# A change to a kernel

A Trainium2 kernel in raw Bass. Each change is traced through the code before it is run; then its result is given, and at the end why.

## The inputs

From the reference program:

~~~python
D_MODEL = 2048
BATCH = 1
SEQ = 256
DEPTH = 1
MIX_WIDTH = D_MODEL
DIFF_WIDTH = MIX_WIDTH // 2
MLA_WIDTH = MIX_WIDTH - DIFF_WIDTH
DH_DIFF = 64
DV_DIFF = 2 * DH_DIFF
H_DIFF = DIFF_WIDTH // DV_DIFF
QK_NOPE = 128
QK_ROPE = 64
QK_HEAD = QK_NOPE + QK_ROPE
V_MLA = 128
H_MLA = MLA_WIDTH // V_MLA
Q_LORA = 512
KV_LORA = 256
ROPE_THETA = 10000.0
D_FF = ((8 * D_MODEL + 3 * 256 - 1) // (3 * 256)) * 256
REL_BUCKETS = 32
REL_MAX_DIST = 128
Q_BLOCK = 128
EPS = 1e-6
Q_DIFF_COLS = H_DIFF * 2 * DH_DIFF
K_DIFF_COLS = H_DIFF * 2 * DH_DIFF
V_DIFF_COLS = H_DIFF * DV_DIFF
IN_COLS = Q_DIFF_COLS + K_DIFF_COLS + V_DIFF_COLS + Q_LORA + KV_LORA + QK_ROPE
MIX_WIDTH_2 = D_MODEL
GROUP_WIDTH = MIX_WIDTH_2 // 4
HEAD_DIM = 128
N_HEADS_PER_MIXER = GROUP_WIDTH // HEAD_DIM
CHUNK = 128
SHORT_CONV = 3
CONFORMER_CONV = 31
POOL_WINDOWS = (2, 4, 8, 16)
POOL_GROUP = GROUP_WIDTH // len(POOL_WINDOWS)
D_FF_2 = ((8 * D_MODEL // 3 + 255) // 256) * 256
PLE_DIM = 256
def setup_inputs(seed=0):
    out = dict(first_inputs(seed))
    for name, value in second_inputs(seed + 1).items():
        if name != "x":
            out[name + "_2"] = value
    return out
def setup_inputs(seed=0):
    import zlib
    import numpy as np
    out = dict(_drawn_inputs(seed))
    spreads = {}
    factors = {'g_norm1': 8.0,
     'g_q_diff': 8.0,
     'g_k_diff': 8.0,
     'lambda_vecs': 8.0,
     'g_subln': 24.021,
     'g_q_a': 8.0,
     'g_kv_a': 8.0,
     'g_q_mla': 8.0,
     'g_k_mla': 8.0,
     'g_norm2': 7.48,
     'sgu_ln_g_2': 49.6,
     'sgu_ln_b_2': 200.0,
     'sgu_b_2': 37.192,
     'cf_conv_b_2': 86.373,
     'cf_ln_g_2': 200.0,
     'cf_ln_b_2': 200.0,
     'norm_ple_g_2': 200.0,
     'norm_mix_g_2': 5.242,
     'pool_w_2': 3.689,
     'pool_scale_2': 8.0,
     'norm_ffn_g_2': 8.0,
     'p_2': 8.0,
     'w_ple_gate_2': 8.0,
     'w_ple_proj_2': 8.0}
    for name, (base, spread) in spreads.items():
        noise = np.random.default_rng([zlib.crc32(name.encode()), seed]).standard_normal(out[name].shape)
        drawn = base * np.exp(spread * noise) if base else spread * noise
        out[name] = __import__('jax').numpy.asarray(drawn.astype(out[name].dtype))
    for name, factor in factors.items():
        out[name] = (out[name] * factor).astype(out[name].dtype)
    return out
~~~

## The kernel

This version passes the check below. Parts that the changes do not touch are left out, as marked.

~~~python
import math
from contextlib import ExitStack
import concourse.bass as bass
import numpy as np
from concourse import mybir
F32 = mybir.dt.float32
F32R = mybir.dt.float32r
I32 = mybir.dt.int32
ALU = mybir.AluOpType
ACT = mybir.ActivationFunctionType
AX = mybir.AxisListType
P = 128
S = 256
TT = S // P
D = 2048
KT = D // P
NW = 512
PK = 2
UP = KT // PK
DFF = 5632
FFN_STEPS = DFF // NW
RAW, SPLIT = 6, 3
HEADS = 8
DH = 64
NOPE, ROPE, QK = 128, 64, 192
VW = 128
# ... lines 27 to 30 left out
QUARTERS = 4
# ... lines 32 to 38 left out
AHEAD = SPLIT
# ... lines 40 to 72 left out
FIRST, PIECES = stages()
LO_DVE = FIRST["ffn1"] + UP
LO_MIX, LO_POOL = FIRST["in2"] + 6, FIRST["ffn2"] + UP
# ... lines 76 to 87 left out
def in1_piece(p):
    if p < UP * IN1_QUARTERED:
        quarter, rest = p // (2 * IN1_QUARTERED), p % (2 * IN1_QUARTERED)
# ... lines 91 to 100 left out
LATE, LATE_TILES = 1, 4
# ... lines 102 to 106 left out
AUX = {"cols": (8, 9, 10, 11, 15, 16), "cq": 12, "ckv": 14, "mix1": 17, "gate": 25, "gate2": 29, "h2": 33, "in2": 41, "conf": 49, "pool": 52, "pool_w": 54, "su": 60, "ffn2": 66, "p": 74, "ple": 75}
OPERANDS = {"h1": 0, "cq": 8, "ckv": 10, "mix1": 11, "h2": 19}
# ... lines 109 to 114 left out
def build(nc, io):
    with ExitStack() as ctx:
        def sem(name):
            return ctx.enter_context(nc.semaphore(name))
# ... lines 119 to 126 left out
        fm_hi = at("fm_hi", 68, [P, KT, S], F32R)
        fm_lo = at("fm_lo", 84, [P, KT, S], F32R)
        fm_t = at("fm_t", 84, [P, KT, S])
        gate = at("gate", 100, [P, D])
# ... lines 131 to 141 left out
        gain2 = at("gain2", 110.8125, [P, KT])
        shift2 = at("shift2", 110.875, [P, KT])
# ... lines 144 to 176 left out
        bias = at("bias", 201, [P, 2, TT, S])
        turn = at("turn", 205, [P, 4, TT, ROPE // 2 * 2])
        rope_t = at("rope_t", 174, [P, 2, HEADS * ROPE // 2])
        stage = at("stage", 189, [P, 4, PK * S])
# ... lines 181 to 187 left out
        evac2 = at("evac2", 197, [P, TT, NW])
# ... lines 189 to 210 left out
        emb_t = at("emb_t", 146, [P, 2, TT, NW])
        final_g = at("final_g", 100, [P, D])
        result = at("result", 154, [P, TT, D])
        ps = ctx.enter_context(nc.psum_tensor("ps", [P, 8, NW], F32))
        raw_landed = [sem(f"raw_landed{i}") for i in range(RAW)]
        hi_ready, lo_ready, pieces_used = sem("hi_ready"), sem("lo_ready"), sem("pieces_used")
        ada_landed = [sem(f"ada_landed{i}") for i in range(ADA)]
        ada_used, rows_ready, c_ready = sem("ada_used"), sem("rows_ready"), sem("c_ready")
        gated, h1_ready, lo_dve = sem("gated"), sem("h1_ready"), sem("lo_dve")
        unit_read, down_read = sem("unit_read"), sem("down_read")
        aux_filled, aux_drained = sem("aux_filled"), sem("aux_drained")
        stage_hi, stage_lo = sem("stage_hi"), sem("stage_lo")
        small_landed, x_landed, consts_ready = sem("small_landed"), sem("x_landed"), sem("consts_ready")
        gate_landed = sem("gate_landed")
        step = sem("step")
        sumsq_act, rstd_ready, y_scaled = sem("sumsq_act"), sem("rstd_ready"), sem("y_scaled")
        c_landed, c_tanh_ready = sem("c_landed"), sem("c_tanh_ready")
        lam_ready, lam_exp = sem("lam_ready"), sem("lam_exp")
        qkv_read, squares = sem("qkv_read"), sem("squares")
        lat_ready, qk_ready, mla_ready = sem("lat_ready"), sem("qk_ready"), sem("mla_ready")
        heads_turned, heads_copied, logits_done = sem("heads_turned"), sem("heads_copied"), sem("logits_done")
        maxes, exps_done, mix_ready = sem("maxes"), sem("exps_done"), sem("mix_ready")
        mix_turned, mix_copied, pv_done, pv_read = sem("mix_turned"), sem("mix_copied"), sem("pv_done"), sem("pv_read")
        bias_landed = [sem("bias_landed0"), sem("bias_landed1")]
        bias_used = sem("bias_used")
        tanh_done, hidden_ready, hidden_turned = sem("tanh_done"), sem("hidden_ready"), sem("hidden_turned")
        hid_hi_ready, hid_lo_ready = sem("hid_hi_ready"), sem("hid_lo_ready")
        out_landed = sem("out_landed")
        y_ready, sub_ready, sub_squared = sem("y_ready"), sem("sub_ready"), sem("sub_squared")
        pool_step, silu_step = sem("pool_step"), sem("silu_step")
        x_ready, x_cols, x_squared = sem("x_ready"), sem("x_cols"), sem("x_squared")
        block2_landed, sgu_masked, p_landed, final_landed = sem("block2_landed"), sem("sgu_masked"), sem("p_landed"), sem("final_landed")
        conf_ready, conf_padded, conf_centred = sem("conf_ready"), sem("conf_padded"), sem("conf_centred")
        sq_ready, conf_y, conf_silu = sem("sq_ready"), sem("conf_y"), sem("conf_silu")
        gelu_in, gelu_tanh, v_ready, su_ready = sem("gelu_in"), sem("gelu_tanh"), sem("v_ready"), sem("su_ready")
        short_ready, pooled_ready = sem("short_ready"), sem("pooled_ready")
        part_ready, part_hi, part_lo = sem("part_ready"), sem("part_hi"), sem("part_lo")
        tap_done, emb_tanh = sem("tap_done"), sem("emb_tanh")
        last_act, last_dve = sem("last_act"), sem("last_dve")
        block = ctx.enter_context(nc.Block())
        def sp_block2(sp, piece):
            def units(name, view, order):
                for n, u in enumerate(order):
                    for j in range(UP):
                        p = FIRST[name] + n * UP + j
                        if name == "in2" and (n, j) == (0, RAW):
                            sp.wait_ge(x_cols, 4)
                            for dst, key in ((sgu_g, "sgu_ln_g_2"), (sgu_b, "sgu_ln_b_2")):
                                sp.dma_start(dst[:, :], bass.AP(io[key].tensor, 0, [[0, P], [1, NW]])).then_inc(block2_landed, 16)
# ... lines 260 to 282 left out
        def sp_ffn(sp, piece, name, g_view, u_view, d_view, between=None):
            f = FIRST[name]
            for m in range(2 * UP):
                if m == RAW and between:
                    between()
                piece(f + m, (f + m) % RAW, (g_view, u_view)[m // UP], m % UP, 0)
            with sp.Fori(0, FFN_STEPS - 1) as i:
                for m in range(24):
                    p = i * 24 + f + 16 + m
                    slot = (f + 16 + m) % RAW
                    if m < 16:
                        piece(p, slot, (g_view, u_view)[m // UP], m % UP, i + 1)
# ... lines 295 to 307 left out
        def _(sp):
# ... lines 309 to 326 left out
            def bias_load(h):
                for t in range(TT):
                    src = bass.AP(io["rel_bias"].tensor, h * P * 2 * S + S - 1 - t * P, [[2 * S - 1, P], [1, S]])
                    sp.dma_start(bias[:, h % 2, t, :], src).then_inc(bias_landed[h % 2], 16)
# ... lines 331 to 340 left out
            sp.dma_start(gate[:, :], bass.AP(io["b_ada"].tensor, 2 * D, [[0, P], [1, D]])).then_inc(gate_landed, 16)
# ... lines 342 to 346 left out
        def act_block2(env, operand_hi, squares_x, operand_while):
            act, split, splits, split_body = env
            f, o = FIRST["in2"], FIRST["out2"]
            following = [f + AHEAD + LATE]
# ... lines 351 to 353 left out
            def z_unit(n):
                u = IN2_ORDER[n]
                act.wait_ge(pieces_used, f + UP * (n + 1))
                act.wait_ge(unit_read, N_OUT1 + n)
# ... lines 358 to 365 left out
                last.then_inc(unit_read, 1)
            def gelu(t):
                act.wait_ge(gelu_in, t + 1)
                act.activation(work[:, t, :], work[:, t, :], ACT.Tanh, scale=GELU_C * 0.044715).then_inc(gelu_tanh, 1)
# ... lines 370 to 377 left out
            for k in range(2):
                act.wait_ge(aux_filled, AUX["conf"] + k + 1)
                act.activation(padded[:, 2 * k:2 * k + 2, 30:30 + S],
                               ps[:, aux_bank(AUX["conf"] + k), :].rearrange("p (e t) -> p e t", e=2), ACT.Copy).then_inc(conf_padded, 1)
            act.wait_ge(conf_padded, 2)
            for b in range(4):
                act.activation(conv[:, b, :], padded[:, b, 0:S], ACT.Identity, scale=col_c[:, b:b + 1],
                               bias=col_b[:, 44 + b:45 + b]).then_inc(tap_done, 1)
# ... lines 386 to 388 left out
            for k in range(2):
                act.wait_ge(aux_filled, AUX["pool"] + k + 1)
                act.activation(pooled[:, 2 * k:2 * k + 2, :].rearrange("p k t -> p (k t)"), ps[:, aux_bank(AUX["pool"] + k), :], ACT.Copy)\
# ... lines 392 to 395 left out
            for k in range(2):
                act.wait_ge(aux_filled, AUX["pool_w"] + k + 1)
                for e in range(2):
                    g = 2 * k + e
                    last = act.activation(mix_part(3)[:, g, :], ps[:, aux_bank(AUX["pool_w"] + k), e * S:(e + 1) * S], ACT.Copy,
                                          scale=col_b[:, 48 + g:49 + g])
# ... lines 402 to 413 left out
            for k in range(2):
                act.wait_ge(aux_filled, AUX["su"] + k + 1)
                act.activation(mix_part(0)[:, 2 * k:2 * k + 2, :].rearrange("p k t -> p (k t)"), ps[:, aux_bank(AUX["su"] + k), :], ACT.Copy,
                               scale=0.5).then_inc(part_hi, 1)
# ... lines 418 to 424 left out
            act.activation(mix_part(1), part[:, 0, :, :], ACT.Copy).then_inc(part_hi, 1)
            his(o + 11)
            act.wait_ge(conf_y, 1)
            for b in range(4):
                last = act.activation(part[:, 1, b, :], conv[:, b, :], ACT.Tanh, scale=col_half[:, b:b + 1], bias=col_half[:, 4 + b:5 + b])
# ... lines 430 to 432 left out
            act.activation(mix_part(2), part[:, 1, :, :], ACT.Copy, scale=0.5).then_inc(part_hi, 1)
            his(o + 2 * UP + AHEAD)
            operand_while(FIRST["out2"], UP, 4, AUX["ffn2"], col_b[:, 0:16], ahead=True)
            operand_hi(p_hi, unit_gain, 1, AUX["p"])
            act_ffn(env, "ffn2", FFN_STEPS, operand_while)
            splits(FIRST["ple_p"] + AHEAD, FIRST["ple_g"] + AHEAD)
            g = FIRST["ple_g"]
            for u in range(4):
                splits(g + UP * u + AHEAD, g + UP * (u + 1) + AHEAD)
                act.wait_ge(pieces_used, g + UP * (u + 1))
                if u >= 2:
                    act.wait_ge(x_cols, 12 + u - 1)
                for t in range(TT):
                    last = act.activation(emb_t[:, u % 2, t, :], ps[:, 2 * ((35 + u) % 2) + t, :], ACT.Tanh, scale=x_half[:, t:t + 1])
# ... lines 447 to 451 left out
            act.activation(result[:, 0, 0:1024], result[:, 0, 0:1024], ACT.Copy, scale=x_rstd[:, 0:1]).then_inc(last_act, 1)
        def act_ffn(env, name, done, operand_while):
            act, split, splits, split_body = env
            f = FIRST[name]
            def gate_tanh(j, used):
                act.wait_ge(pieces_used, used)
                if done:
                    for t in range(TT):
                        last = act.activation(silu_t[:, t, :], ps[:, t, :], ACT.Tanh, scale=x_half[:, t:t + 1])
                else:
                    last = act.activation(silu_t[:, :, :], ps[:, 0:2, :], ACT.Tanh, scale=0.5)
                last.then_inc(tanh_done, 1)
            def hidden_hi(n):
                act.wait_ge(hidden_turned, n)
                act.activation(hid_hi[:, :, :].rearrange("p k t -> p (k t)"), ps[:, 2:4, :].rearrange("p b t -> p (b t)"), ACT.Copy)\
                   .then_inc(hid_hi_ready, 1)
            splits(f + AHEAD + 1, f + UP + AHEAD)
            if done:
                act.wait_ge(rstd_ready, 4)
            gate_tanh(0, f + 8)
            splits(f + UP + AHEAD, f + 2 * UP + AHEAD)
            with act.Fori(0, FFN_STEPS - 1) as i:
                hidden_hi(i + done + 1)
                split_body(i, f + 2 * UP + AHEAD, 24, range(8))
                gate_tanh(i, i * 24 + f + 24)
                split_body(i, f + 2 * UP + AHEAD, 24, range(8, 24))
            hidden_hi(done + FFN_STEPS)
            p = f + 16 + 24 * (FFN_STEPS - 1)
            if done:
                operand_while(p, 2, 8, AUX["ple"], col_b[:, 16:32], False)
            else:
                operand_while(p, 2, 0, AUX["in2"], col_a[:, 112:128])
        @block.scalar
        def _(act):
            def split(p, slot, hi_slot, rounds, width=NW):
                act.wait_ge(raw_landed[slot], rounds)
                if not isinstance(p, int) or p >= SPLIT:
                    act.wait_ge(pieces_used, p - SPLIT + 1)
                act.activation(w_hi[:, hi_slot, :, 0:width], raw[:, slot, :, 0:width], ACT.Copy).then_inc(hi_ready, 1)
            def splits(a, b, width=NW):
                for p in range(a, min(b, PIECES)):
                    split(p, p % RAW, p % SPLIT, 16 * (p // RAW + 1), width)
            def split_body(i, a, body, which):
                for m in which:
                    p = a + m
                    split(i * body + p, p % RAW, p % SPLIT, i * (16 * (body // RAW)) + 16 * (p // RAW + 1))
            def operand_hi(dst, gain, banks, first_bank, start=0, shift=None):
                for k in range(start, banks):
                    act.wait_ge(aux_filled, first_bank + k + 1)
                    bank = ps[:, aux_bank(first_bank + k), :]
                    for kt in (2 * k, 2 * k + 1):
                        src, scale = bank[:, kt % 2 * S:(kt % 2 + 1) * S], gain[:, kt:kt + 1]
                        if shift is None:
                            last = act.activation(dst[:, kt, :], src, ACT.Copy, scale=scale)
                        else:
                            last = act.activation(dst[:, kt, :], src, ACT.Identity, scale=scale, bias=shift[:, kt:kt + 1])
                    last.then_inc(stage_hi, 1)
            def squares_x(before, u):
                act.wait_ge(x_cols, before + u + 1)
                cols = slice(u * NW, (u + 1) * NW)
                for t in range(TT):
                    last = act.activation(y[:, t, cols], x[:, t, cols], ACT.Square, accum_out=x_sq[:, 4 * t + u:4 * t + u + 1])
                last.then_inc(x_squared, 1)
            def operand_while(p, unit_pieces, before, bank, gain, late=True, ahead=False):
                if not ahead:
                    splits(p + AHEAD, p + 2 * unit_pieces + AHEAD)
                for u in range(4):
                    squares_x(before, u)
                    operand_hi(fm_hi, gain, 2 * u + 2, bank, 2 * u)
                    if u < 2:
                        splits(p + (2 + u) * unit_pieces + AHEAD, p + (3 + u) * unit_pieces + AHEAD)
                    if u == 2 and late:
                        splits(p + 4 * unit_pieces + AHEAD, p + 4 * unit_pieces + AHEAD + LATE)
            def scale_x(n):
                act.wait_ge(rstd_ready, n)
                for q in range(4):
                    act.activation(y[:, 0, q * NW:(q + 1) * NW], x[:, 0, q * NW:(q + 1) * NW], ACT.Copy,
                                   scale=rstd[:, 0:1]).then_inc(y_scaled, 1)
            act_ffn_env = (act, split, splits, split_body)
            act.dma_start(c_in[:, :], io["c"]).then_inc(c_landed, 16)
            act.dma_start(columns[:, :], io["cols"]).then_inc(small_landed, 16)
# ... lines 533 to 535 left out
            act.activation(c_tanh[:, :], c_in[:, :], ACT.Tanh, scale=0.5).then_inc(c_tanh_ready, 1)
# ... lines 537 to 541 left out
            for q in range(4):
                for t, done in enumerate((y_scaled, y_ready)):
                    act.activation(y[:, t, q * NW:(q + 1) * NW], x[:, t, q * NW:(q + 1) * NW], ACT.Copy,
                                   scale=rstd[:, t:t + 1]).then_inc(done, 1)
# ... lines 546 to 548 left out
            def copy_rows(group, dst):
                act.wait_ge(ada_used, ADA_FIRST[group + 1])
                act.activation(dst, ps[:, ADA_BANK, :], ACT.Copy).then_inc(rows_ready, 1)
            def h1_hi(quarter):
                for k in (2 * quarter, 2 * quarter + 1):
                    act.wait_ge(h1_ready, k + 1)
                    act.activation(fm_hi[:, 2 * k:2 * k + 2, :], fm_t[:, 2 * k:2 * k + 2, :], ACT.Copy).then_inc(stage_hi, 1)
            part_splits(0, AHEAD)
            act.wait_ge(lam_ready, 2)
            act.activation(lam[:, 0:2], lam[:, 2:4], ACT.Exp).then_inc(lam_exp, 1)
            for g in range(QUARTERS):
                copy_rows(g, mod_rows[:, g, :])
                h1_hi(g)
                part_splits(6 * g + AHEAD, 6 * g + 6 + AHEAD)
            part_splits(24 + AHEAD, 32 + AHEAD)
            operand_hi(cq_hi, col_b[:, 64:68], 2, AUX["cq"])
            operand_hi(ckv_hi, col_b[:, 68:70], 1, AUX["ckv"])
            part_splits(32 + AHEAD, 48 + AHEAD)
            copy_rows(G_SHIFT2, mod_rows[:, 0, :])
            act.wait_ge(unit_read, 6)
            for t in range(TT):
                act.activation(y[:, t, :], qkv[:, t, 0:2048], ACT.Square).then_inc(squares, 1)
            part_splits(48 + AHEAD, 64 + AHEAD)
            act.wait_ge(unit_read, 8)
            following = 64 + AHEAD
            for u in range(7):
                r = 8 + u
                end = FIRST["q_b"] + 2 * u + 2 if u < 3 else FIRST["kv_b"] + u - 2
                splits(following, min(74, end + AHEAD))
                following = min(74, end + AHEAD)
                act.wait_ge(pieces_used, end)
                dst, n = (q_mla, u) if u < 3 else (kv_mla, u - 3)
                for t in range(TT):
                    last = act.activation(dst[:, t, :, :].rearrange("p h d -> p (h d)")[:, n * NW:(n + 1) * NW],
                                          ps[:, 2 * (r % 2) + t, :], ACT.Copy)
                last.then_inc(unit_read, 1)
                if u == 2:
                    copy_rows(G_SHIFT2 + 1, mod_rows[:, 1, :])
                if u == 3:
                    act.wait_ge(unit_read, 11)
# ... lines 589 to 591 left out
            def copy_heads(n):
# ... lines 593 to 599 left out
                for a in range(2):
                    last = act.activation(qk_t[:, n % 2, a, :], ps[:, 4, a * S:(a + 1) * S], ACT.Copy, scale=gains[a])
                if n >= HEADS and n % 2 == 0:
                    last = act.activation(pe_t[:, n // 2 % 2, :, :].rearrange("p a t -> p (a t)"), ps[:, 1, :], ACT.Copy)
                last.then_inc(heads_copied, 1)
            def exps(n):
# ... lines 606 to 609 left out
                for c in range(comps):
                    for t in range(TT):
                        k = 2 * c + t
                        if n < HEADS:
                            src, scale = probs[:, n % 2, c, t, :], 1.0
                        else:
                            src, scale = ps[:, 2 * (n % 2), t * S:(t + 1) * S], QK ** -0.5
                        last = act.activation(probs[:, n % 2, c, t, :], src, ACT.Exp, bias=row_max[:, n % 2, k:k + 1],
                                              scale=scale, accum_out=row_sum[:, n % 2, k:k + 1])
                last.then_inc(exps_done, 1)
            def copy_mix(n):
# ... lines 621 to 623 left out
                act.activation(mixed_t[:, n % 2, :, :].rearrange("p k t -> p (k t)"), ps[:, 6, :], ACT.Copy).then_inc(mix_copied, 1)
            copy_heads(0)
            act.wait_ge(unit_read, 15)
# ... lines 627 to 630 left out
            for s in range(2 * HEADS + 1):
# ... lines 632 to 639 left out
                if s == 2:
                    splits(FIRST["out1"], FIRST["out1"] + AHEAD)
                if s == 2 * HEADS:
                    copy_rows(G_GATE + 1, gate2_rows[:, :])
                if 3 <= s < HEADS + 3:
                    n = s - 3
                    act.wait_ge(pv_read, n + 1)
                    for t in range(TT):
                        last = act.activation(qkv[:, t, n * VW:(n + 1) * VW], y[:, t, n * VW:(n + 1) * VW], ACT.Square,
                                              accum_out=ssq[:, 48 + 8 * t + n:49 + 8 * t + n])
                    last.then_inc(sub_squared, 1)
            operand_hi(fm_hi, gsub, 8, AUX["mix1"])
            splits(74 + AHEAD, 82 + AHEAD)
# ... lines 653 to 661 stand in the diff
            operand_hi(fm_hi, gain2, 4, AUX["h2"], shift=shift2)
            splits(FIRST["ffn1"] + AHEAD, FIRST["ffn1"] + AHEAD + 1)
            operand_hi(fm_hi, gain2, 8, AUX["h2"], 4, shift2)
            act_ffn(act_ffn_env, "ffn1", 0, operand_while)
            act_block2(act_ffn_env, operand_hi, squares_x, operand_while)
        def pool_block2(pool, rests, rest_loop):
            rests(FIRST["in2"] + AHEAD, LO_MIX)
            pool.wait_ge(block2_landed, 5 * 16)
            pool.affine_select(out=sgu_rows[:, :, :], in_=sgu_rows[:, :, :], compare_op=ALU.is_ge, fill=0.0, base=0,
                               pattern=[[0, 4], [-1, P]], channel_multiplier=1).then_inc(sgu_masked, 1)
            pool.wait_ge(part_hi, 5)
            pool.wait_ge(part_lo, 2)
            pool.tensor_tensor(mix_lo[:, 4:8, :], part[:, 0, :, :], mix_hi[:, 4:8, :], ALU.subtract).then_inc(part_lo, 1)
            pool_ffn(rests, rest_loop, "ffn2", LO_POOL - FIRST["ffn2"])
            rests(FIRST["ple_p"] + AHEAD, PIECES)
        def pool_ffn(rests, rest_loop, name, first):
            f = FIRST[name]
            rests(f + first, f + 16 + AHEAD)
            rest_loop(f + 16 + AHEAD, FFN_STEPS - 1, 24)
            p = f + 16 + 24 * (FFN_STEPS - 1)
            rests(p + AHEAD, p + UP + AHEAD)
        @block.gpsimd
        def _(pool):
            def rest(p, slot, hi_slot, width=NW):
                pool.wait_ge(hi_ready, p + 1)
                pool.tensor_tensor(w_lo[:, slot, :, 0:width], raw[:, slot, :, 0:width], w_hi[:, hi_slot, :, 0:width],
                                   ALU.subtract).then_inc(lo_ready, 1)
            def rests(a, b, width=NW):
                for p in range(a, min(b, PIECES)):
                    rest(p, p % RAW, p % SPLIT, width)
            def rest_loop(a, n, body):
                with pool.Fori(0, n) as i:
                    for m in range(body):
                        p = a + m
                        rest(i * body + p, p % RAW, p % SPLIT)
# ... lines 697 to 710 left out
            pool_ffn(rests, rest_loop, "ffn1", LO_DVE - FIRST["ffn1"])
            pool_block2(pool, rests, rest_loop)
        def dve_block2(env):
# ... lines 714 to 721 left out
            def low_taps(p, end, n):
                for k in range(p, end):
                    lows(f + k + 1)
                    tap(n + k - p)
            def drained(banks):
                for _ in range(banks):
# ... lines 728 to 732 left out
            dve.wait_ge(unit_read, N_OUT1 + 2)
# ... lines 734 to 756 left out
            dve.wait_ge(unit_read, N_OUT1 + 5)
# ... lines 758 to 798 left out
            dve.wait_ge(aux_drained, env["counts"]["aux"])
# ... lines 800 to 802 left out
            dve.wait_ge(unit_read, N_OUT1 + 7)
# ... lines 804 to 843 left out
            dve.wait_ge(aux_drained, env["counts"]["aux"])
# ... lines 845 to 868 left out
            for u in range(4):
# ... lines 870 to 874 left out
                last.then_inc(unit_read, 1)
                dve.wait_ge(unit_read, 28 + u)
# ... lines 877 to 892 left out
            for u in range(4):
                e = emb_t[:, u % 2, :, :]
                cols = slice(u * NW, (u + 1) * NW)
                dve.wait_ge(emb_tanh, u + 1)
                dve.tensor_scalar(e, e, 1.0, 0.5, ALU.add, ALU.mult).then_inc(unit_read, 1)
                dve.wait_ge(unit_read, N_OUT2 + 4 + u + 1)
                link(dve.tensor_tensor(e, e, emb[:, :, cols], ALU.mult))
                dve.tensor_tensor(x[:, :, cols], x[:, :, cols], e, ALU.add).then_inc(x_cols, 1)
# ... lines 901 to 908 left out
        def dve_ffn(env, name, done, next_gain):
            dve, link = env["dve"], env["link"]
            f = FIRST[name]
            def silu(j, up_end, first):
# ... lines 913 to 918 left out
                if done:
# ... lines 920 to 928 left out
            def add_down(m, d, end, bank=4):
                dve.wait_ge(pieces_used, end)
                cols = slice(d * NW, (d + 1) * NW)
                if not done:
                    for t in range(TT):
                        product = ps[:, bank + 2 * (d % 2) + t, :]
                        last = dve.tensor_tensor(product, product, gate2[:, cols], ALU.mult)
# ... lines 936 to 938 left out
                for t in range(TT):
                    last = dve.tensor_tensor(x[:, t, cols], ps[:, bank + 2 * (d % 2) + t, :], x[:, t, cols], ALU.add)
                last.then_inc(down_read, 1)
            silu(done, f + 16, done == 0)
            hidden_lo(done + 1)
            with dve.Fori(0, FFN_STEPS - 1) as i:
                silu(i + done + 1, i * 24 + f + 32, False)
                for d in range(4):
                    add_down(i * 4 + 4 * done + d, d, i * 24 + f + 34 + 2 * d)
                hidden_lo(i + done + 2)
            f += 16 + 24 * (FFN_STEPS - 1)
            for d in range(4):
                m = 4 * (done + FFN_STEPS - 1) + d
# ... lines 952 to 954 left out
                if d:
                    env["operand_lo"](fm_hi, fm_lo, next_gain, 2 * d, 2 * d - 2)
            env["operand_lo"](fm_hi, fm_lo, next_gain, 8, 6)
        @block.vector
        def _(dve):
            counts = {"step": 0, "aux": 0, "stage": OPERANDS["cq"], "low": LO_MIX}
            def link(ins):
                counts["step"] += 1
                ins.then_inc(step, 1)
                dve.wait_ge(step, counts["step"])
            def aux():
                b = counts["aux"]
                counts["aux"] += 1
                dve.wait_ge(aux_filled, b + 1)
                return ps[:, aux_bank(b), :]
            def rsqrt(dst, src, tmp):
                link(dve.tensor_scalar(dst.bitcast(I32), src.bitcast(I32), 1, None, ALU.arith_shift_right))
                link(dve.tensor_scalar(dst.bitcast(I32), dst.bitcast(I32), -1, 0x5F3759DF, ALU.mult, ALU.add))
                for _ in range(3):
                    link(dve.tensor_tensor(tmp, dst, dst, ALU.mult))
                    link(dve.scalar_tensor_tensor(tmp, tmp, -0.5, src, ALU.mult, ALU.mult))
                    link(dve.scalar_tensor_tensor(dst, tmp, 1.5, dst, ALU.add, ALU.mult))
# ... lines 977 to 992 left out
                dve.tensor_scalar(x_half, x_rstd, 0.5, None, ALU.mult)
                link(dve.scalar_tensor_tensor(x_gate, x_rstd, 0.5, x_rstd, ALU.mult, ALU.mult))
                dve.sem_inc(rstd_ready, 1)
            def operand_lo(hi, lo, gain, banks, start=0):
                for k in range(start, banks):
                    bank = aux()
                    counts["stage"] += 1
                    dve.wait_ge(stage_hi, counts["stage"])
                    for kt in (2 * k, 2 * k + 1):
                        last = dve.scalar_tensor_tensor(lo[:, kt, :], bank[:, kt % 2 * S:(kt % 2 + 1) * S], gain[:, kt:kt + 1],
                                                        hi[:, kt, :], ALU.mult, ALU.subtract)
                    last.then_inc(stage_lo, 1)
                    dve.wait_ge(stage_lo, counts["stage"])
                    dve.sem_inc(aux_drained, 1)
# ... lines 1007 to 1019 stand in the diff
            def rest(p):
                slot, width = p % RAW, in1_width(p) if p < FIRST["q_b"] else NW
                dve.wait_ge(hi_ready, p + 1)
                dve.tensor_tensor(w_lo[:, slot, :, 0:width], raw[:, slot, :, 0:width], w_hi[:, p % SPLIT, :, 0:width],
                                  ALU.subtract).then_inc(lo_dve, 1)
            def modulation(half, shift, shift_bias, gain, scale_bias, norm_gain):
                bank = aux().rearrange("p (b q r) -> p q b r", b=4, q=4)
                cols = slice(8 * half, 8 * half + 8)
                def column(tile):
                    return tile[:, cols].rearrange("p (q b) -> p q b", q=2)
                dve.tensor_tensor(column(shift), bank[:, 0:2, :, 0], column(shift_bias), ALU.add)
                link(dve.tensor_tensor(column(gain), bank[:, 2:4, :, 0], column(scale_bias), ALU.add))
                dve.sem_inc(aux_drained, 1)
                link(dve.scalar_tensor_tensor(gain[:, cols], gain[:, cols], 1.0, norm_gain[:, cols], ALU.add, ALU.mult))
            def lows(end):
                for p in range(counts["low"], end):
                    rest(p)
                counts["low"] = max(counts["low"], end)
            def modulation1(quarter):
                bank = aux().rearrange("p (b q r) -> p q b r", b=4, q=4)
                cols = slice(4 * quarter, 4 * quarter + 4)
                dve.tensor_tensor(shift1[:, cols], bank[:, 0, :, 0], col_a[:, 32 + 4 * quarter:36 + 4 * quarter], ALU.add)
                link(dve.tensor_tensor(gain1[:, cols], bank[:, 1, :, 0], col_a[:, 48 + 4 * quarter:52 + 4 * quarter], ALU.add))
                dve.tensor_tensor(shift1[:, cols], bank[:, 2, :, 0], shift1[:, cols], ALU.add)
                link(dve.tensor_tensor(gain1[:, cols], bank[:, 3, :, 0], gain1[:, cols], ALU.add))
                dve.sem_inc(aux_drained, 1)
                link(dve.scalar_tensor_tensor(gain1[:, cols], gain1[:, cols], 1.0, col_a[:, 16 + 4 * quarter:20 + 4 * quarter],
                                              ALU.add, ALU.mult))
            def h1_scale(k):
                for kt in (2 * k, 2 * k + 1):
                    last = dve.tensor_scalar(fm_t[:, kt, :], fm_t[:, kt, :], gain1[:, kt:kt + 1], shift1[:, kt:kt + 1], ALU.mult, ALU.add)
                last.then_inc(h1_ready, 1)
            def h1_lo(k):
                dve.wait_ge(stage_hi, k + 1)
                dve.tensor_tensor(fm_lo[:, 2 * k:2 * k + 2, :], fm_t[:, 2 * k:2 * k + 2, :], fm_hi[:, 2 * k:2 * k + 2, :],
                                  ALU.subtract).then_inc(stage_lo, 1)
# ... lines 1056 to 1060 left out
            def copy_unit(r, end, dst, width=NW, scale=None, bank=None):
                dve.wait_ge(pieces_used, end)
                for t in range(TT):
                    src = ps[:, (2 * (r % 2) if bank is None else bank) + t, 0:width]
                    if scale is None:
                        last = dve.tensor_copy(dst(t), src)
                    else:
                        last = dve.tensor_scalar(dst(t), src, scale[:, t:t + 1], None, ALU.mult)
                last.then_inc(unit_read, 1)
            env = dict(dve=dve, link=link, aux=aux, rsqrt=rsqrt, mean_to_rstd=mean_to_rstd, x_norm=x_norm,
                       operand_lo=operand_lo, lows=lows, copy_unit=copy_unit, counts=counts)
# ... lines 1072 to 1102 left out
            def latents():
                for t in range(TT):
                    link(dve.scalar_tensor_tensor(evac2[:, t, :], lat[:, t, 0:NW], 1.0 / 512, lat[:, t, 0:NW],
                                                  ALU.mult, ALU.mult, accum_out=ssq[:, t:t + 1]))
                    link(dve.scalar_tensor_tensor(evac2[:, t, 0:256], lat[:, t, NW:768], 1.0 / 256, lat[:, t, NW:768],
# ... lines 1108 to 1119 left out
            def in1_evacuate(r):
                if r == 0:
                    copy_unit(0, in1_end(0), lambda t: lat[:, t, 0:NW], bank=IN1_BANKS[0])
                elif r == 1:
                    copy_unit(1, in1_end(1), lambda t: lat[:, t, NW:832], LAT_TAIL, bank=IN1_BANKS[1])
                    dve.wait_ge(unit_read, 2)
# ... lines 1126 to 1131 left out
            for p in range(FIRST["out1"]):
# ... lines 1133 to 1141 left out
                if p == 53:
                    dve.wait_ge(unit_read, 6)
# ... lines 1144 to 1198 left out
            def logits(n):
                q = n % 2
                dve.wait_ge(logits_done, n + 1)
                if n < HEADS:
                    dve.wait_ge(bias_landed[q], 32 * (n // 2 + 1))
                    ins = dve.scalar_tensor_tensor(probs[:, q, :, :, :].rearrange("p c t k -> p c (t k)"), ps[:, 2 * q:2 * q + 2, :],
                                                   DH ** -0.5,
                                                   bias[:, q, :, :].rearrange("p t k -> p (t k)").unsqueeze(1).to_broadcast([P, 2, TT * S]),
# ... lines 1207 to 1233 left out
            def read_pv(n):
                dve.wait_ge(pv_done, n + 1)
                src = ps[:, 5, 0:TT * VW].rearrange("p (t d) -> p t d", t=TT)
                if n < HEADS:
                    last = dve.tensor_copy(y[:, :, n * VW:(n + 1) * VW], src)
                else:
                    for t in range(TT):
                        last = dve.tensor_scalar(y[:, t, n * VW:(n + 1) * VW], src[:, t, :], row_inv[:, n % 2, t:t + 1], None, ALU.mult)
                last.then_inc(pv_read, 1)
            for s in range(2 * HEADS + 2):
# ... lines 1244 to 1249 left out
                if s == 3:
                    for p in range(FIRST["out1"], FIRST["out1"] + AHEAD):
                        rest(p)
# ... lines 1253 to 1259 left out
                if s in (4, 5):
                    rope_queries(s - 4)
                if s == 12:
                    dve.wait_ge(sub_squared, HEADS)
                    link(dve.tensor_scalar(ssq[:, 0:16], ssq[:, 48:64], 1.0 / VW, EPS, ALU.mult, ALU.add))
                    rsqrt(rstd[:, 0:16], ssq[:, 0:16], rtmp[:, 0:16])
                if s in (13, 14):
                    t = s - 13
                    v = y[:, t, 0:1024].rearrange("p (h d) -> p h d", d=VW)
                    dve.tensor_tensor(v, v, spread(8 * t, VW), ALU.mult).then_inc(sub_ready, 1)
            operand_lo(fm_hi, fm_lo, gsub, 8)
# ... lines 1271 to 1277 stand in the diff
                    row = (gate, gate2)[u]
                    dve.wait_ge(gate_landed, 32)
                    for q in range(4):
                        bank = aux()
                        dve.tensor_tensor(row[:, q * NW:(q + 1) * NW], bank, row[:, q * NW:(q + 1) * NW], ALU.add)\
# ... lines 1283 to 1300 stand in the diff
                rest(FIRST["ffn1"] + k)
            dve_ffn(env, "ffn1", 0, col_a[:, 112:128])
            dve_block2(env)
        def pe_block2(env, counts):
            pe, fill, turn_tiles, turn_y, product, unit = (env[k] for k in ("pe", "fill", "turn_tiles", "turn_y", "product", "unit"))
            f = FIRST["in2"]
            def z_unit(n, part=None):
                if n == 0:
                    pe.wait_ge(down_read, LEAD + 4 * FFN_STEPS)
                    b = 2 * (N_OUT1 % 2)
                    banks = (ps[:, b, :], ps[:, b + 1, :])
                    product(fm_hi, fm_lo, KT, f, banks, operand_after=27, part=range(LATE_TILES))
                    env["turn_x"](0, 3)
                    product(fm_hi, fm_lo, KT, f, banks, operand_after=27, part=range(LATE_TILES, KT))
                    return
                unit(N_OUT1 + n, fm_hi, fm_lo, KT, f + UP * n, part=part)
            def token_tiles(tile):
                return lambda kt, t: tile[:, t, kt * P:(kt + 1) * P]
# ... lines 1319 to 1335 left out
            pe.wait_ge(unit_read, N_OUT1 + 3)
# ... lines 1337 to 1377 left out
            pe.wait_ge(unit_read, N_OUT1 + 8)
# ... lines 1379 to 1393 left out
            pe_ffn(env, "ffn2", FFN_STEPS, N_OUT2, AUX["ple"], 35)
# ... lines 1395 to 1398 left out
        def pe_ffn(env, name, done, units, aux_before, operand_after):
            pe, product = env["pe"], env["product"]
            f = FIRST[name]
            def gate_up(j, p, like, first):
                banks = (ps[:, 0, :], ps[:, 1, :])
                if first:
                    early = range(LATE_TILES if done else 6)
                    pe.wait_ge(unit_read, units)
# ... lines 1407 to 1441 left out
            pe.wait_ge(down_read, LEAD + 4 * (done + FFN_STEPS - 1))
            pe.wait_ge(hid_lo_ready, done + FFN_STEPS)
# ... lines 1444 to 1449 left out
        def _(pe):
            counts = {"aux": 0}
# ... lines 1452 to 1465 left out
            def turn_y(n, start=0, banks=8):
                def src(kt, t):
                    if t == 0 and kt % 4 == 0:
                        pe.wait_ge(y_scaled, 4 * (n - 1) + kt // 4 + 1)
                        pe.wait_ge(y_ready, 4 * (n - 1) + kt // 4 + 1)
                    return y[:, t, kt * P:(kt + 1) * P]
                turn_tiles(banks, src, start)
            def product(hi, lo, kts, p, banks, width=NW, like=None, operand_after=None, mixers=False, part=None):
                like = p if like is None else like
                for kt in part or range(kts):
                    piece = like + kt // PK
                    tile = MIX_TILES[kt] if mixers else kt
                    if mixers and kt % 4 == 0:
                        pe.wait_ge(part_lo, kt // 4 + 1)
                    if kt % PK == 0:
                        if operand_after is not None:
                            pe.wait_ge(stage_lo, operand_after + kt // 2 + 1)
                        by_dve, count = low_count(piece)
                        pe.wait_ge(lo_dve if by_dve else lo_ready, p + (kt // PK + count - piece))
# ... lines 1485 to 1491 left out
            def unit(r, hi, lo, kts, p, width=NW, operand_after=None, mixers=False, part=None):
                if r >= 2 and (part is None or part.start == 0):
                    pe.wait_ge(unit_read, r - 1)
                product(hi, lo, kts, p, (ps[:, 2 * (r % 2), :], ps[:, 2 * (r % 2) + 1, :]), width, None, operand_after, mixers, part)
            def ada(n):
# ... lines 1497 to 1503 left out
                for q in range(4):
                    kt = 2 * m + q // 2 if group < QUARTERS else m
# ... lines 1506 to 1548 left out
            for p in range(6 * QUARTERS, FIRST["q_b"]):
                r, j = in1_piece(p)
                if j == 0:
                    pe.wait_ge(unit_read, r - 1)
# ... lines 1553 to 1557 left out
                if p == in1_end(3) - 1:
                    pe.wait_ge(lat_ready, 1)
                    pe.wait_ge(unit_read, 3)
# ... lines 1561 to 1575 left out
            def turn_heads(n):
                if n == 0:
                    pe.wait_ge(aux_drained, counts["aux"])
# ... lines 1579 to 1584 left out
                for a in range(2):
                    for t in range(TT):
                        if n < HEADS:
                            src = qkv[:, t, a * 1024 + n * P:a * 1024 + (n + 1) * P]
                        else:
                            src = (q_mla, kv_mla)[a][:, t, n - HEADS, 0:NOPE]
                        last = pe.transpose(ps[:, 4, a * S + t * P:a * S + (t + 1) * P], src, ident[:, :])
                if n >= HEADS and n % 2 == 0:
                    h = n - HEADS
                    for a in range(2):
                        for t in range(TT):
                            src = (q_pe, k_pe)[a][:, t, h:h + 2, :].rearrange("p h d -> p (h d)")
                            last = pe.transpose(ps[:, 1, a * S + t * P:a * S + (t + 1) * P], src, ident[:, :])
                last.then_inc(heads_turned, 1)
            def head_logits(n):
# ... lines 1600 to 1603 left out
                elif n == 0:
                    pe.wait_ge(unit_read, 15)
# ... lines 1606 to 1618 left out
            def turn_mix(n):
# ... lines 1620 to 1625 left out
                for k in range(2):
                    for t in range(TT):
                        src = mixed[:, n % 2, t, k * P:(k + 1) * P] if n < HEADS else probs[:, n % 2, 0, t, k * P:(k + 1) * P]
# ... lines 1629 to 1674 left out
    for first, end, part in ADA_GROUPS:
# ... lines 1676 to 1708 left out
def kernel(**inputs):
# ... lines 1710 to 1719 left out
    for name, a in laid_out(given).items():
        a = _np.ascontiguousarray(a)
        arrays[f"in_{name}"] = a
        io[name] = nc.dram_tensor(f"in_{name}", a.shape, F32, kind="ExternalInput").ap()
    io["out"] = nc.dram_tensor("out_0", (1, S, D), F32, kind="ExternalOutput").ap()
# ... lines 1725 to 1727 left out
~~~

## The check

Each version is built for the chip and then run in the instruction-level simulator with its race detector on. The run must end, and the outputs must be finite and agree with the reference within bounds. A version can fail by a data race, a semaphore race, a deadlock, NaN or inf, wrong values, a read of memory that it has not written, or a refusal by the build. The simulator fills memory that was never written with NaN and refuses most reads of bytes that still belong to an earlier tile.

## Change 1, to the kernel above

~~~diff
--- before.py
+++ after.py
@@ -653,9 +653,9 @@
             for u in range(4):
                 if u < 3:
                     splits(82 + 8 * u + AHEAD, 90 + 8 * u + AHEAD)
-                act.wait_ge(x_ready, u + 1)
                 cols = slice(u * NW, (u + 1) * NW)
                 for t in range(TT):
+                    act.wait_ge(x_ready, TT * u + t + 1)
                     last = act.activation(y[:, t, cols], x[:, t, cols], ACT.Square, accum_out=x_sq[:, 4 * t + u:4 * t + u + 1])
                 last.then_inc(sumsq_act, 1)
             scale_x(2)
@@ -1007,13 +1007,13 @@
             def h2_lo(k):
                 bank = aux()
                 counts["stage"] += 1
-                dve.wait_ge(stage_hi, counts["stage"])
                 if k >= 4:
                     dve.wait_ge(stage_lo, counts["stage"] - 4)
                 for kt in (2 * k, 2 * k + 1):
                     last = dve.tensor_scalar(stage[:, k % 4, kt % 2 * S:(kt % 2 + 1) * S], bank[:, kt % 2 * S:(kt % 2 + 1) * S],
                                              gain2[:, kt:kt + 1], shift2[:, kt:kt + 1], ALU.mult, ALU.add)
                 link(last)
+                dve.wait_ge(stage_hi, counts["stage"])
                 dve.sem_inc(aux_drained, 1)
                 dve.tensor_tensor(fm_lo[:, 2 * k:2 * k + 2, :].rearrange("p k t -> p (k t)"), stage[:, k % 4, :],
                                   fm_hi[:, 2 * k:2 * k + 2, :].rearrange("p k t -> p (k t)"), ALU.subtract).then_inc(stage_lo, 1)
@@ -1271,7 +1271,7 @@
             following = FIRST["out1"] + AHEAD
             for u in range(4):
                 end = FIRST["out1"] + UP * (u + 1)
-                for p in range(following, min(end + AHEAD, FIRST["ffn1"])):
+                for p in range(following, min(end + AHEAD, FIRST["ffn1"] + AHEAD - 1)):
                     rest(p)
                 following = end + AHEAD
                 if u < 2:
@@ -1283,18 +1283,20 @@
                            .then_inc(aux_drained, 1)
                     dve.wait_ge(aux_drained, counts["aux"])
                 dve.wait_ge(pieces_used, end)
-                for t in range(TT):
-                    last = dve.tensor_tensor(evac2[:, t, :], ps[:, 2 * ((15 + u) % 2) + t, :], gate[:, u * NW:(u + 1) * NW], ALU.mult)
-                last.then_inc(unit_read, 1)
-                dve.wait_ge(unit_read, 16 + u)
-                for t in range(TT):
-                    last = dve.tensor_tensor(x[:, t, u * NW:(u + 1) * NW], x[:, t, u * NW:(u + 1) * NW], evac2[:, t, :], ALU.add)
-                last.then_inc(x_ready, 1)
-                dve.wait_ge(x_ready, u + 1)
+                cols = slice(u * NW, (u + 1) * NW)
+                for t in range(TT):
+                    gated_out = dve.tensor_tensor(evac2[:, t, :], ps[:, 2 * ((15 + u) % 2) + t, :], gate[:, cols], ALU.mult)
+                    if t == TT - 1:
+                        gated_out.then_inc(unit_read, 1)
+                        dve.wait_ge(unit_read, 16 + u)
+                    else:
+                        link(gated_out)
+                    dve.tensor_tensor(x[:, t, cols], x[:, t, cols], evac2[:, t, :], ALU.add).then_inc(x_ready, 1)
+                dve.wait_ge(x_ready, TT * (u + 1))
             norm_x()
-            for k in range(3):
-                rest(FIRST["ffn1"] + k)
-            for k in range(3):
+            h2_lo(0)
+            rest(FIRST["ffn1"] + 2)
+            for k in range(1, 3):
                 h2_lo(k)
             for k in range(3, UP):
                 h2_lo(k)
~~~

### Trace

1. The diff, hunk by hunk.
 - ACT `Square` loop: the one wait `x_ready >= u+1` becomes `x_ready >= TT*u+t+1` before each `t`. It touches `x`, `y` and `x_sq`.
 - `h2_lo`: the `stage_hi` wait moves from before the two `tensor_scalar` reads of `bank` to after `link(last)`. It touches the PSUM aux banks of "h2", `stage`, `aux_drained`, `fm_hi` and `fm_lo`.
 - DVE out1 loop bound: `FIRST["ffn1"]` becomes `FIRST["ffn1"] + AHEAD - 1`. It touches `w_lo`, `hi_ready` and `lo_dve`.
 - DVE out1 evacuation: multiply and add alternate per `t`, and `x_ready` rises twice per `u`. After `norm_x` the order is `h2_lo(0)`, `rest(ffn1+2)`, `h2_lo(1)`, `h2_lo(2)`.

2. Numbers for the piece stream. The printed `splits(74 + AHEAD, 82 + AHEAD)` before the out1 loop and the cap `min(74, ...)` put `FIRST["out1"]` at 74. Four units of `UP` = 8 put `FIRST["ffn1"]` at 106, and `AHEAD` = 3.

3. `x_ready` arithmetic. DVE at u=0 raises it to 1 (t=0) and 2 (t=1); at u=2 to 5 and 6; at u=3 to 7 and 8. ACT waits for 1, 2, then 5, 6, then 7, 8. DVE closes each trip on `dve.wait_ge(x_ready, TT * (u + 1))`, that is 2, 4, 6, 8. Could an ACT wait be met by another increment? All printed increments come from DVE, a strict FIFO, and between the two adds stands the wait on `unit_read`. Each value therefore names one add. Any use of `x_ready` in the left-out lines cannot be judged here.

4. Evacuation order, u=0. At t=0, `evac2[:, 0, :]` is written and `link(gated_out)` waits for it, so the add reads settled bytes. At t=1 the multiply raises `unit_read` to 16 and `dve.wait_ge(unit_read, 16 + u)` holds the add. Does that one increment free both PSUM banks for PE? The t=0 bank read finished at `link`, before the t=1 multiply issued, so it does. At u=3 the value is 19, the same number as before. The next trip's write of `evac2[:, 0, :]` comes after `x_ready >= TT*(u+1)`, so both adds are complete. Operand memories are unchanged: one PSUM and one SBUF input, then two SBUF inputs over the full 128 partitions.

5. `y` on ACT. The square for t=0 now starts earlier and overwrites `y[:, 0, cols]`. Who may still read `y`? PE transposed it into the "mix1" banks, and ACT has already passed `operand_hi(fm_hi, gsub, 8, AUX["mix1"])`, which waits for all eight fills. The reads are over.

6. `rest` loop. The ranges are u=0: 77..84; u=1: 85..92; u=2: 93..100; u=3: `min(109, 108)`, so 101..107. Pieces 106 and 107 now precede `pieces_used >= 106`. Does that block? `rest(107)` needs `hi_ready >= 108`, hence ACT split 107, which needs `pieces_used >= 105`. ACT makes splits 101..108 at u=2 before its `x_ready` wait 5, and its earlier waits, 3 and 4, are met by DVE's u=1. PE reaches 105 with lows up to 104, which DVE issued earlier in the same loop, and unit 18's `unit_read >= 17`, which u=1 supplied. No cycle arises.

7. Overwrites by those rests. Slots are 106 % 6 = 4 and 107 % 6 = 5, last held by pieces 100 and 101. Split 106 waited for `pieces_used >= 104`, and split 107 for 105, so both old pieces are spent. `lo_dve` still counts in the order 105, 106, 107, 108, 109.

8. `rest(108)` after `h2_lo(0)` needs split 108, which needs `pieces_used >= 106`, a value DVE has already waited for. `h2_lo(0)` needs ACT's `stage_hi`, and ACT comes to `operand_hi(fm_hi, gain2, 4, ...)` after `scale_x(2)`, which needs only `rstd_ready` from `norm_x`. The order stays live, and lows 106..108 are ready before h2 operands 1 and 2.

9. `stage` in `h2_lo`. For k=4 to 7 the `stage_lo` wait at `counts["stage"] - 4` still guards the slot. For k=0 to 3, could an earlier owner of those bytes still be read by ACT? `aux()` waits for PE's fill, PE's `turn_y` waits for `y_scaled` and `y_ready`, and ACT raises `y_scaled` after its earlier work. That path remains. The subtraction reads `stage` after `link(last)` and `fm_hi` after `stage_hi`, and `aux_drained` still follows both engines' reads.

10. The PSUM bank in `h2_lo`. What orders DVE's read of the bank against ACT's? ACT runs `act.wait_ge(aux_filled, first_bank + k + 1)` and then two `activation` reads of `ps[:, aux_bank(first_bank + k), :]`, raising `stage_hi` on the second. DVE runs `dve.wait_ge(aux_filled, b + 1)` inside `aux()` and then two `tensor_scalar` reads of the same bank. For k=0 both wait for 34, `AUX["h2"]` being 33. Formerly `stage_hi >= 20` stood before DVE's reads, so ACT had finished with the bank. Now that wait comes after `link(last)`, when DVE's reads are already complete.

11. Does another line restore that order? For k=0, DVE's preceding work is `norm_x`, which releases ACT rather than following its bank read. For k=1, DVE has waited for `stage_hi >= 20`, which covers only bank k=0; ACT's read of bank 1 is raised as 21, and DVE waits for that only after its own reads. For k=7 the guard is `stage_lo >= 23`, DVE's own semaphore. Nothing orders the pair for any k from 0 to 7. Both engines wake on the same PE increment and read all 128 partitions, thus the same bank and quadrants.

12. Is a pair of reads harmless? The Trainium skill's PSUM page says that two different engines on one bank and quadrant collide, ScalarE read with VectorE read included, whether or not the bytes are the same. The hardware does not arbitrate, and colliding readers mostly get wrong data. By contrast `operand_lo` keeps its `stage_hi` wait before touching the bank. Whether the simulator's detector counts two reads is not shown by any printed line.

13. Weighing. The finer `x_ready` counts, the evacuation and the early rests close. The one fault found is the unordered ACT and DVE access to each "h2" bank, possible for all eight k and likely from k=0. If the check enforces the bank rule for reads, the first failure will be a PSUM bank conflict; if it looks only at pairs with a write, the version should pass. The forecast is a bank conflict, with real doubt about read against read.

Verdict before the run: it fails with a data race (chance of passing: 42 in 100).

### Result

The version failed with a data race.

~~~text
PsumBankConflict: PSUM bank conflict (core 0): Activation READ(ps) and the earlier DVE READ(ps) both use PSUM bank 5, partitions 0-31, and nothing orders them: the earlier instruction is DVE instruction #484 and engine Activation is only synchronized with DVE instructions through #479.
Prior Instruction I-4390 : DVE TensorScalarPtr out=[dt.float32@stage_103_set+256:[[2048, 128], [1, 256]]] in=[dt.float32@ps_set+2816:[[4096, 128], [1, 256]], dt.float32@gain2_68_set+1:[[16, 128], [1, 1]], dt.float32@shift2_69_set+1:[[16, 128], [1, 1]]] op0=AluOpType.mult reverse0=False op1=AluOpType.add reverse1=False apply_transpose=False is_tensor_scalar_addr=False is_scalar_tensor_tensor=False is_tensor_tensor_scan=False negate_second_output=False  update:S[step]++1
Current Instruction I-1773 : ACT Activation wait:S[aux_filled]>=34 out=[dt.float32r@fm_hi_54_set:[[4096, 128], [1, 256]]] in=[dt.float32@ps_set+2560:[[4096, 128], [1, 256]], dt.float32@shift2_69_set:[[16, 128], [1, 1]], dt.float32@gain2_68_set:[[16, 128], [1, 1]], 0] func=ActivationFunctionType.Identity 
~~~

## Trying a fix

Steps 10 and 11 found this: DVE #484 is the second `tensor_scalar` of `h2_lo(0)` (`ps_set+2816`, bank 5), and I-1773 is ACT's first read of that bank (`ps_set+2560`), released by `aux_filled` >= 34. The repair must put the `stage_hi` wait back before DVE's reads, for all k.

~~~diff
--- before.py
+++ after.py
@@ -1008,4 +1008,5 @@
                 bank = aux()
                 counts["stage"] += 1
+                dve.wait_ge(stage_hi, counts["stage"])
                 if k >= 4:
                     dve.wait_ge(stage_lo, counts["stage"] - 4)
@@ -1014,5 +1015,4 @@
                                              gain2[:, kt:kt + 1], shift2[:, kt:kt + 1], ALU.mult, ALU.add)
                 link(last)
-                dve.wait_ge(stage_hi, counts["stage"])
                 dve.sem_inc(aux_drained, 1)
                 dve.tensor_tensor(fm_lo[:, 2 * k:2 * k + 2, :].rearrange("p k t -> p (k t)"), stage[:, k % 4, :],
~~~

ACT raises `stage_hi` on its second read of each bank, so the restored wait orders DVE's reads after both, for k from 0 to 7. ACT's `operand_hi` on "h2" needs only PE's fills and `rstd_ready`, so no cycle arises. The finer `x_ready` counts and the early rests stay; the remaining risk is a second fault among them that the bank conflict hid, such as an order with left-out lines. Chance of passing: 85 in 100.

The patched version passed the check.

The run confirms that the restored wait removes the conflict; the patched version was not run on a chip. It cures the fault, but gives up the `h2_lo` hunk: DVE's scaling no longer overlaps ACT's reads. "for all k" is more than needed: `rest(110)` already orders k=5 to 7. "needs only PE's fills and `rstd_ready`" is false: before k=4, split 109 waits for `pieces_used` 107. That no cycle runs through that wait rests on the passing run, since PE's lines there are partly left out. No run tested the kept hunks singly.

## Why change 1 failed

The rule that decides the case is on the Trainium skill's PSUM page, and the message enforces it: two engines may not be in one bank and quadrant at once, reads included. In the passing kernel `dve.wait_ge(stage_hi, counts["stage"])` stood before DVE's reads, so ACT had left the bank. A chip would be harmed whenever the reads overlap, since the page measured `PSUM_COLLISION` and wrong data. This kernel was not run on one.

The trace in hindsight. The forecast was right. Steps 10 and 11 decided it. Step 11 is false for k=5 to 7, and with it step 13's "all eight k": `rest(110)`, between `h2_lo(4)` and `h2_lo(5)`, waits for `hi_ready` 111, and ACT makes split 110 only in `act_ffn`, after its `operand_hi` reads up to k=7. The recount agrees with the trace on rests up to 107, split 107 at `pieces_used` 105, `stage_hi` 20 and 21, and `stage_lo` 23. Step 12's doubt, whether the detector counts two reads, is settled: it does. The message reports k=0; that the pair is unordered for k=1 to 4 too follows from the printed code but was not run. Steps 3 and 9 lean partly on left-out lines. The patched version keeps the `x_ready` count per `t`, the alternating evacuation, the early rests and `rest(FIRST["ffn1"] + 2)` after `h2_lo(0)`, and it passed, which supports steps 3 to 8. No second fault showed.

To carry over. When a change moves a semaphore wait past a PSUM read, check whether that wait was what kept another engine's access to the same bank and quadrant apart, even when both only read.
